# A change to a kernel

A Trainium2 kernel in raw Bass. Each change is traced through the code before it is run; then its result is given, and at the end why.

## The inputs

From the reference program:

~~~python
D_MODEL = 2048
BATCH = 1
SEQ = 256
DEPTH = 1
ALPHA = (2.0 * DEPTH) ** 0.25
BETA = (8.0 * DEPTH) ** -0.25
LN_EPS = 1e-5
RMS_EPS = 1e-6
HG_DK = 128
HG_DV = 128
HG_HEADS = D_MODEL // 128
HG_WIDTH = HG_HEADS * HG_DK
HG_CHUNK = 64
AT_DH = 128
AT_HEADS = D_MODEL // 128
AT_WIDTH = AT_HEADS * AT_DH
KV_RANK = D_MODEL // 8
IDX_HEADS = 16
IDX_DIM = 128
TOPK_MAX = 256
Q_BLOCK = 128
REL_BUCKETS = 32
REL_MAX_DIST = 128
MEM_LEN = 256
MEM_HEADS = 4
MEM_DH = D_MODEL // MEM_HEADS
PEER_HEADS = 8
PEER_NKEYS = 128
PEER_N = PEER_NKEYS * PEER_NKEYS
PEER_DKEY = 256
PEER_TOPK = 16
PEER_BLOCK = 128
IN_SIZES = (HG_WIDTH, HG_WIDTH, HG_WIDTH, HG_WIDTH, AT_WIDTH, KV_RANK, IDX_HEADS * IDX_DIM, IDX_DIM, IDX_HEADS, D_MODEL, D_MODEL)
IN_COLS = sum(IN_SIZES)
kernel_name = 'hgrn2_dsa_peer_gated_hybrid'
_drawn_inputs = setup_inputs
def setup_inputs(seed: int = 0) -> dict:
    key = jax.random.key(seed)
    ks = jax.random.split(key, 32)
    L, D = DEPTH, D_MODEL
    nrm = lambda k, shape, s: jax.random.normal(k, shape, jnp.float32) * s
    return {
        'x': nrm(ks[0], (BATCH, SEQ, D), 1.0),
        'mem': nrm(ks[1], (BATCH, MEM_LEN, D), 1.0),
        'w_in': nrm(ks[2], (L, D, IN_COLS), D ** -0.5),
        'lb_logits': nrm(ks[3], (L + 1, HG_WIDTH), 0.1),
        'hg_norm_g': 1.0 + nrm(ks[4], (L, HG_WIDTH), 0.02),
        'kv_norm_g': 1.0 + nrm(ks[5], (L, KV_RANK), 0.02),
        'ik_norm_g': 1.0 + nrm(ks[6], (L, IDX_DIM), 0.02),
        'ik_norm_b': nrm(ks[7], (L, IDX_DIM), 0.02),
        'w_uk': nrm(ks[8], (L, AT_HEADS, KV_RANK, AT_DH), KV_RANK ** -0.5),
        'w_uv': nrm(ks[9], (L, AT_HEADS, KV_RANK, AT_DH), KV_RANK ** -0.5 * BETA),
        'rel_bias': nrm(ks[10], (REL_BUCKETS, AT_HEADS), 0.5),
        'w_branch_a': nrm(ks[11], (L, HG_WIDTH, D), HG_WIDTH ** -0.5 * BETA),
        'w_branch_b': nrm(ks[12], (L, AT_WIDTH, D), AT_WIDTH ** -0.5 * BETA),
        'w_mix_out': nrm(ks[13], (L, D, D), D ** -0.5 * BETA),
        'ln1_g': 1.0 + nrm(ks[14], (L, D), 0.02),
        'ln1_b': nrm(ks[15], (L, D), 0.02),
        'w_cq': nrm(ks[16], (L, D, D), D ** -0.5),
        'w_ck': nrm(ks[17], (L, D, D), D ** -0.5),
        'w_cv': nrm(ks[18], (L, D, D), D ** -0.5 * BETA),
        'w_co': nrm(ks[19], (L, D, D), D ** -0.5 * BETA),
        'ln2_g': 1.0 + nrm(ks[20], (L, D), 0.02),
        'ln2_b': nrm(ks[21], (L, D), 0.02),
        'w_pq': nrm(ks[22], (L, D, PEER_HEADS * PEER_DKEY), D ** -0.5),
        'peer_keys': nrm(ks[23], (L, PEER_HEADS, 2, PEER_NKEYS, PEER_DKEY // 2), (PEER_DKEY // 2) ** -0.5),
        'peer_u': nrm(ks[24], (L, PEER_N, D), D ** -0.5),
        'peer_v': nrm(ks[25], (L, PEER_N, D), BETA),
        'ln3_g': 1.0 + nrm(ks[26], (L, D), 0.02),
        'ln3_b': nrm(ks[27], (L, D), 0.02),
    }
def setup_inputs(seed=0):
    import zlib
    import numpy as np
    out = dict(_drawn_inputs(seed))
    spreads = {}
    factors = {'hg_norm_g': 5.447,
     'kv_norm_g': 8.0,
     'ik_norm_g': 5.139,
     'ik_norm_b': 6.561,
     'ln3_g': 2.897,
     'ln3_b': 2.826}
    for name, (base, spread) in spreads.items():
        noise = np.random.default_rng([zlib.crc32(name.encode()), seed]).standard_normal(out[name].shape)
        drawn = base * np.exp(spread * noise) if base else spread * noise
        out[name] = jnp.asarray(drawn.astype(out[name].dtype))
    for name, factor in factors.items():
        out[name] = (out[name] * factor).astype(out[name].dtype)
    return out
~~~

## The kernel

This version passes the check below. Parts that the changes do not touch are left out, as marked.

~~~python
import math
from contextlib import ExitStack
import numpy as np
import concourse.bass as bass
from concourse import mybir
F32 = mybir.dt.float32
U32 = mybir.dt.uint32
ALU = mybir.AluOpType
ACT = mybir.ActivationFunctionType
AX = mybir.AxisListType
P = 128
D = 2048
SEQ = 256
TB = SEQ // P
KT = D // P
UN = 256
UPM = D // UN
DEPTH = 1
ALPHA = (2.0 * DEPTH) ** 0.25
# ... lines 20 to 23 left out
CHUNK = 64
# ... lines 25 to 30 left out
MEM_HEADS = 4
MEM_DH = D // MEM_HEADS
PEER_HEADS = 8
NKEYS = 128
PK = 16
NE = PEER_HEADS * PK
BATCH = 4
BATCHES = NE // BATCH
# ... lines 39 to 46 stand in the diff
C_CKV = 5 * D
C_IQ = C_CKV + 256
C_IK = C_IQ + D
# ... lines 50 to 67 left out
PLACE = {(tb, u): tb * UNITS + n for tb in range(TB) for n, u in enumerate(units_of(tb))}
LOADS = len(PLACE)
def stored_at(u):
    for first, kinds, end in ((U_HG, 4, U_CK), (U_GA, 2, U_AQ), (U_AQ, 2, U_WB)):
# ... lines 72 to 75 left out
def steps_in_order():
    order = []
    for tb in range(TB):
# ... lines 79 to 88 left out
        order += [(tb, name, j) for name in ("CQ", "CO") for j in range(4)]
        order += [(tb, "PQ", 0), (tb, "SC", 0), (tb, "PQ", 1)]
        for k in range(2, PEER_HEADS):
            order += [(tb, "PQ", k), (tb, "SC", k - 1)]
# ... lines 93 to 106 stand in the diff
    return 4 // (tb + 1)
K_ID, K_MEAN, K_AMASK, K_RESET, K_CAUS, K_IOTA = 0, 128, 256, 384, 896, 1280
K_ALPHA = 1296
# ... lines 110 to 130 left out
        self.eng, self.sem, self.k = eng, sem, 0
    def link(self, ins):
        ins.then_inc(self.sem, 1)
        self.k += 1
        self.eng.wait_ge(self.sem, self.k)
def trunk_layer(nc, x_tok, x_cols, mem_cols, units, const, hits, rel_bias, lb_logits, hg_norm, ln2_cols, kv_g, ik_g, ik_b,
# ... lines 137 to 139 left out
    with ExitStack() as ctx:
        def sem(name):
            return ctx.enter_context(nc.semaphore(name))
        SIZE = 53200
        arena = ctx.enter_context(nc.sbuf_tensor("arena", [P, SIZE], F32))
        top = [0]
        def take(n):
            top[0] += n
            assert top[0] <= SIZE, top[0]
            return arena[:, top[0] - n:top[0]]
        def inside(region, at, n):
# ... lines 151 to 157 stand in the diff
        scores = take(D)
        picks = take(512)
        ckv_t = take(512)
# ... lines 161 to 164 left out
        gates = [take(NE) for _ in range(TB)]
# ... lines 166 to 168 left out
        i16f = take(32)
        top_s = take(PK)
        pos = take(PK).bitcast(U32)
# ... lines 172 to 180 stand in the diff
        mix_t = oc_t = keys_t = R_M
        ob_t = R_B
        states = H1
        mem_t = inside(rows_area, 0, 4096)
# ... lines 185 to 193 stand in the diff
        ckv, ikw, cn = (inside(R_B, 256 * n, 256) for n in range(3))
        row_kv, row_ikg, row_ikb = inside(R_B, 768, 256), inside(R_B, 1024, 128), inside(R_B, 1152, 128)
        iq = inside(S, 0, 2048)
# ... lines 197 to 210 left out
        diag = inside(S, 0, 4 * P)
        sc2, cand, eq = inside(picks, 0, 256), inside(picks, 256, 256), picks
        ident, mean_m = inside(C, K_ID, P), inside(C, K_MEAN, P)
# ... lines 214 to 219 left out
        mv, mv3 = inside(small, 104, 2), inside(small, 106, 2)
        m8 = inside(small, 108, 8)
        nmax, esum, rec = (inside(small, 116 + 4 * n, 4) for n in range(3))
        eps_ln, eps_rms = inside(small, 128, 1), inside(small, 129, 1)
        rs, rs3 = inside(small, 130, 1), inside(small, 131, 1)
# ... lines 225 to 227 left out
        g8 = inside(small, 176, 8)
        PS = ctx.enter_context(nc.psum_tensor("PS", [P, 8, 512], F32))
        PJ = [PS[:, b, :] for b in range(4)]
        B = [PS[:, 4 + b, :] for b in range(4)]
# ... lines 232 to 242 left out
        proj_done = sem("proj_done")
        evac_done = sem("evac_done")
# ... lines 245 to 262 left out
        ss_done, mv_done, rn_done, cn_done, cn_ps, cn_sb, eps_set, rb_ps, rb_sb = (
            sem(n) for n in ("ss_done", "mv_done", "rn_done", "cn_done", "cn_ps", "cn_sb", "eps_set", "rb_ps", "rb_sb"))
        lbe_done, lbd_done = sem("lbe_done"), sem("lbd_done")
        sidx_ps, relu_sb, acc_done, sel_done = (sem(n) for n in ("sidx_ps", "relu_sb", "acc_done", "sel_done"))
        mixa_done, mixb_done = sem("mixa_done"), sem("mixb_done")
        kv_ps, kv_sb, lg_ps, lg_rd, bias_rd, p_exp, p_ready, pt_ps, pt_sb, ob_ps, ob_sb = (
            sem(n) for n in ("kv_ps", "kv_sb", "lg_ps", "lg_rd", "bias_rd", "p_exp", "p_ready", "pt_ps", "pt_sb", "ob_ps", "ob_sb"))
        z_done, lnv_done, lnr_done, h_done, tr_ps, tr_sb = (
            sem(n) for n in ("z_done", "lnv_done", "lnr_done", "h_done", "tr_ps", "tr_sb"))
        unit_var, ts_ps, ts_sb, tv_sb = (sem(n) for n in ("unit_var", "ts_ps", "ts_sb", "tv_sb"))
        h_final = sem("h_final")
# ... lines 274 to 282 stand in the diff
        @block.sync
        def _(sp):
            def load_unit(tb, u):
                p = PLACE[tb, u]
                if p >= RING:
                    sp.wait_ge(proj_done, p - RING + 1)
                sp.dma_start(W[p % RING], units[stored_at(u)]).then_inc(w_landed[p % RING], 16)
# ... lines 290 to 300 left out
            def load_kept(m):
# ... lines 302 to 305 left out
                there = kv_head[m % 2]
# ... lines 307 to 309 left out
            for n in range(PIECES):
                ks = slice(n * KT // PIECES, (n + 1) * KT // PIECES)
                cols = slice(n * 4096 // PIECES, (n + 1) * 4096 // PIECES)
                sp.dma_start(xt.rearrange("p (k t) -> p k t", k=KT)[:, ks, :], x_block[:, ks, 0:P]).then_inc(x_in[n], 16)
                sp.dma_start(W[0][:, cols], units[U_CKV][:, cols]).then_inc(w_landed[0] if n == PIECES - 1 else w0_in[n], 16)
            for tb in range(TB):
                for u in units_of(tb):
# ... lines 317 to 350 left out
                    if tb == 1 and u == U_MIX + 5:
                        sp.wait_ge(kept_out, 48)
                        for m in range(2):
                            load_kept(m)
                    if tb == 1 and u == U_CQ + 4:
                        sp.wait_ge(h_done, 2)
                        sp.dma_start(ln_g[1], ln_rows[2].partition_broadcast(P)).then_inc(ln_in[1], 16)
                        sp.dma_start(ln_b[1], ln_rows[3].partition_broadcast(P)).then_inc(ln_in[1], 16)
                    if tb == 1 and u in (U_CQ + 6, U_CO):
# ... lines 360 to 367 stand in the diff
                for c in range(4):
                    sp.wait_ge(fin_done, 4 * tb + c + 1)
                    sp.dma_start(out[tb][:, c * 512:(c + 1) * 512], done[:, c * 512:(c + 1) * 512]).then_inc(out_done, 16)
            sp.wait_ge(out_done, 16 * 4 * TB)
        @block.gpsimd
        def _(pool):
            nc.gpsimd.memset(eps_ln, LN_EPS).then_inc(eps_set, 1)
# ... lines 375 to 389 left out
            for n in range(2):
# ... lines 391 to 396 left out
                if n == 0:
                    pool.wait_ge(evac_done, evacuated(0, "CV", UPM - 1))
                    for b in range(2):
                        pool.dma_start(vc_scratch.rearrange("p (m b x) -> p b m x", m=MEM_HEADS, b=2)[:, b],
# ... lines 401 to 437 stand in the diff
            def unit(tb, u, step, at, rows, act_t, width=P, halves=(0, 1), ks=range(KT), inputs=None, cols=UN):
                p, s = PLACE[tb, u], STEP[step]
                w, bank = W[p % RING], PJ[s % 4]
                parts = 2 if not rows or width > P else 1
                for n in [n for n in halves if n < parts]:
                    if n == 0 and ks[0] == 0:
                        if p:
                            pe.wait_ge(w_landed[p % RING], 16 * (p // RING + 1))
# ... lines 446 to 628 left out
            def trunk(tb):
# ... lines 630 to 716 left out
                last = MEM_HEADS - 1
# ... lines 718 to 736 left out
                for k in range(2, PEER_HEADS):
                    queries(tb, k)
                    key_scores(tb, k - 1)
# ... lines 740 to 756 stand in the diff
            fn = nc.scalar.activation
            def mark(ins, s, value):
                ins.then_inc(s, 1)
# ... lines 760 to 775 stand in the diff
                act.wait_ge(proj_done, computed(tb, U_IK))
                bank = bank_of(tb, "S0", 0)
                chain.link(fn(ckv, bank[:, 0:256], ACT.Copy))
# ... lines 779 to 805 left out
            def hg_body(tb, j):
# ... lines 807 to 809 left out
                act.wait_ge(proj_done, computed(tb, u + 1))
                if old:
                    act.wait_ge(f_ready, q)
                elif tb:
                    act.wait_ge(h_final, 1)
# ... lines 815 to 817 left out
                act.wait_ge(proj_done, computed(tb, u + 3))
# ... lines 819 to 826 stand in the diff
                evacuate(tb, "I", j, a_v, bank_of(tb, "I", j))
# ... lines 828 to 830 left out
                else:
                    if tb == 0:
# ... lines 833 to 840 stand in the diff
                bank = bank_of(tb, "G", j)
                mark(fn(a_sg, bank, ACT.Sigmoid), gate_rd, q + 1)
                evacuate(tb, "G", j, a_gr, bank)
                act.wait_ge(f_ready, q + 1)
# ... lines 845 to 859 stand in the diff
                if g >= 2:
                    act.wait_ge(acc_done, g_all - 1)
                mark(fn(relu[g % 2], B[2 + g % 2], ACT.Relu, scale=IDX_DIM ** -0.5), relu_sb, g_all + 1)
            def index_queries(tb, j):
                act.wait_ge(proj_done, computed(tb, U_IQ + 2 * j + 1))
# ... lines 865 to 879 left out
            def exps(tb, g):
# ... lines 881 to 883 left out
                for h in range(n):
                    cols = lg[:, h * width:(h + 1) * width]
# ... lines 886 to 911 left out
            def sparse_body(tb, j):
# ... lines 913 to 920 left out
                for n in range(2):
# ... lines 922 to 926 left out
                        gate_out(1, j)
# ... lines 928 to 934 stand in the diff
                n = tb * 8 + which * 4 + j
# ... lines 936 to 965 left out
            def turned_scaled(tb, q):
                act.wait_ge(ts_ps, 4 * tb + q + 1)
                for k in range(4):
                    f = 4 * q + k
                    ins = fn(h_t[:, f * P:(f + 1) * P], B[q][:, k * P:(k + 1) * P], ACT.Identity,
                             scale=ln2_g[:, f:f + 1], bias=ln2_b[:, f:f + 1])
                ins.then_inc(ts_sb, 1)
            def queries_out(tb, k):
                act.wait_ge(proj_done, computed(tb, U_PQ + k))
                if k >= 2:
                    act.wait_ge(tops_rd, PEER_HEADS * tb + k - 1)
                evacuate(tb, "PQ", k, qp[k % 2], bank_of(tb, "PQ", k)[:, 0:256])
# ... lines 978 to 993 stand in the diff
# ... lines 994 to 1003 left out
                else:
# ... lines 1005 to 1018 stand in the diff
                        act.wait_ge(proj_done, computed(tb, U_GA + 4 * j + 2 * n + 1))
# ... lines 1020 to 1025 left out
                        else:
                            if j >= 2:
                                act.wait_ge(mixa_done, 4 * tb + j - 1)
# ... lines 1029 to 1036 stand in the diff
                    sparse_body(tb, j)
                for g in range(3 * (tb + 1), 4 * (tb + 1)):
                    kv_out(tb, g)
# ... lines 1040 to 1058 stand in the diff
                        act.wait_ge(proj_done, computed(0, U_CV + j))
# ... lines 1060 to 1066 left out
                for m in range(MEM_HEADS):
                    if m:
                        cross_exps(tb, m - 1)
                        cross_turned(tb, m - 1)
# ... lines 1071 to 1088 stand in the diff
                act.wait_ge(ln2c_in, 16)
# ... lines 1090 to 1093 left out
                queries_out(tb, 1)
# ... lines 1095 to 1131 stand in the diff
        @block.vector
        def _(dve):
            chain = Chain(dve, dve_chain)
            v = nc.vector
            link = chain.link
            def mark(ins, s, value):
                ins.then_inc(s, 1)
# ... lines 1139 to 1170 stand in the diff
                link(v.match_replace(rest, vals[:, 0:8], src, TAKEN))
                link(v.max(vals[:, 8:16], rest))
                link(v.max_index(idx[:, 8:16], vals[:, 8:16], rest))
            def choose(tb, k):
                dve.wait_ge(evac_done, evacuated(tb, "SC", k))
                for g in range(2):
                    top16(v16[:, g * PK:(g + 1) * PK], i16[:, g * PK:(g + 1) * PK],
                          scores[:, k * 256 + g * P:k * 256 + (g + 1) * P], sc2[:, g * P:(g + 1) * P])
                link(v.tensor_copy(i16f, i16))
                rows = v16[:, 0:PK].unsqueeze(2).to_broadcast([P, PK, PK])
                other = v16[:, PK:2 * PK].unsqueeze(1).to_broadcast([P, PK, PK])
                link(v.tensor_tensor(cand.rearrange("p (a b) -> p a b", a=PK), rows, other, ALU.add))
                top16(top_s, pos, cand, cand)
                link(v.tensor_scalar(posh[:, 0:PK], pos, 4, None, ALU.logical_shift_right))
                link(v.tensor_scalar(posh[:, PK:2 * PK], pos, PK - 1, None, ALU.bitwise_and))
                link(v.tensor_copy(poshf, posh))
                link(v.tensor_tensor(eq.rearrange("p (r a) -> p r a", a=PK), poshf.unsqueeze(2).to_broadcast([P, 2 * PK, PK]),
                                     C[:, K_IOTA:K_IOTA + PK].unsqueeze(1).to_broadcast([P, 2 * PK, PK]), ALU.is_equal))
                eq4 = eq.rearrange("p (h r a) -> p h r a", h=2, a=PK)
                link(v.tensor_tensor(eq4, eq4, i16f.rearrange("p (h a) -> p h a", h=2).unsqueeze(2).to_broadcast([P, 2, PK, PK]),
                                     ALU.mult))
                link(v.reduce_sum(idxh, eq.rearrange("p (r a) -> p r a", a=PK), AX.X))
                cols = slice(k * PK, (k + 1) * PK)
# ... lines 1194 to 1207 stand in the diff
            mark(v.tensor_tensor(lbr[:, 16:32], lbr[:, 16:32], lbm, ALU.subtract), lbd_done, 1)
            dve.wait_ge(lbe_done, 1)
            link(v.tensor_tensor(lbm, lbr[:, 0:16], lbr[:, 16:32], ALU.add))
# ... lines 1211 to 1213 left out
            def norms(tb):
                dve.wait_ge(evac_done, evacuated(tb, "S0", 0))
# ... lines 1216 to 1223 left out
                cols = ikw[:, 0:P]
# ... lines 1225 to 1232 left out
            def next_states(q):
# ... lines 1234 to 1237 left out
                for g in range(4):
# ... lines 1239 to 1242 left out
                    end = 1024 + g * P + (c + 1) * CHUNK - 1
# ... lines 1244 to 1262 left out
            def hg_body(tb, j):
                q = tb * QUADS + j
                old = j > 0
                dve.wait_ge(evac_done, evacuated(tb, "F", j))
                for g in range(4):
                    cols, h = slice(g * P, (g + 1) * P), 4 * j + g
# ... lines 1269 to 1281 stand in the diff
                dve.wait_ge(evac_done, evacuated(tb, "G", j))
                link(v.tensor_tensor(a_gr, a_gr, a_sg, ALU.mult))
# ... lines 1284 to 1290 stand in the diff
                mid = g3[:, :, CHUNK // 2 - 1:CHUNK // 2].to_broadcast([P, 8, CHUNK])
                end = g3[:, :, CHUNK - 1:CHUNK].to_broadcast([P, 8, CHUNK])
# ... lines 1293 to 1297 left out
                for n, src in enumerate((a_q, a_k, a_q, a_k)):
# ... lines 1299 to 1309 stand in the diff
                lo, hi = in_head(tb, g)
# ... lines 1311 to 1331 left out
            def next_biases(tb, g):
                n, g_all = group(tb), groups_before(tb) + g
                width = 512 // n
                loads = 2 if tb == 0 else 4
# ... lines 1336 to 1367 left out
            def second_norm(tb):
# ... lines 1369 to 1371 left out
                for q in range(4):
                    cols = h_tok[tb][:, q * 512:(q + 1) * 512]
# ... lines 1374 to 1393 left out
            def trunk(tb):
# ... lines 1395 to 1399 left out
                q = QUADS * (tb + 1)
# ... lines 1401 to 1418 stand in the diff
                        mark(v.tensor_tensor(mix_t[:, j * 512:(j + 1) * 512], ga[j % 2], yb[j % 2], ALU.mult), mixa_done, 4 * tb + j + 1)
# ... lines 1420 to 1426 stand in the diff
                    biased(tb, g)
                    normed(tb, g)
# ... lines 1429 to 1477 stand in the diff
                mark(v.bn_aggr(mv3, stats[:, 48:72]), var3_done, tb + 1)
                dve.wait_ge(fin_in, 32)
                for c in range(4):
                    cols = slice(c * 512, (c + 1) * 512)
                    link(v.scalar_tensor_tensor(done[:, cols], parts[c], mv3[:, 0:1], fin_g[:, cols], ALU.subtract, ALU.mult))
                dve.wait_ge(root3_done, tb + 1)
                link(v.reciprocal(rs3, rs3))
                for c in range(4):
# ... lines 1486 to 1498 stand in the diff
    n = w.shape[1] // UN
    return w.reshape(KT, P, n, UN).transpose(2, 1, 0, 3).reshape(n, P, KT * UN)
def kernel(**inputs):
# ... lines 1502 to 1510 left out
    order = [cut(C_CKV, 0), cut(C_IK, 0)]
# ... lines 1512 to 1551 left out
~~~

## The check

Each version is built for the chip and then run in the instruction-level simulator with its race detector on. The run must end, and the outputs must be finite and agree with the reference within bounds. A version can fail by a data race, a semaphore race, a deadlock, NaN or inf, wrong values, a read of memory that it has not written, or a refusal by the build. The simulator fills memory that was never written with NaN and refuses most reads of bytes that still belong to an earlier tile. The race detector takes semaphore waits and drains, with what follows from them, as order. Queue order serves between TensorE's matmuls and transposes, except in the row-tile case below; on another engine it does not order a compute instruction's write after an earlier compute instruction's read, whatever the distance. It also counts as data races, when nothing orders them, two engines on one PSUM bank and 32-partition quadrant, reads included; two matmuls from different row tiles of one tiling mode into one bank and quadrant; and two Pool instructions in which different Q7 cores both read or both write the same 16 partitions, the cores being counted from each operand's start partition. A wait on an engine's compute instruction covers its earlier compute instructions. Most reads of SBUF or PSUM bytes last written under another tensor's name are refused, padding included.

## Change 1, to the kernel above

~~~diff
--- before.py
+++ after.py
@@ -39,8 +39,12 @@
 PIECES = 4
 QUADS = HEADS // 4
 RING = 3
-SLOTS = 3
-WIDE_FROM = NE + PK
+SLOTS = 6
+HALF = 56
+FIRST = 72
+SOON = (NE - FIRST) // 2
+GATED = 112
+LAST = 4
 MASKED = -1e30
 TAKEN = -3e38
 C_HQ, C_HF, C_HI, C_HG, C_AQ = 0, D, 2 * D, 3 * D, 4 * D
@@ -93,14 +97,41 @@
         order.append((tb, "SC", PEER_HEADS - 1))
     return order
 STEP = {s: n for n, s in enumerate(steps_in_order())}
+def on_vector(s):
+    if s < SOON:
+        return True
+    if s % NE >= NE - LAST:
+        return False
+    return s % 2 == 1 if s >= NE + 64 else s % 3 == 2
+def summed_to(s):
+    return sum(on_vector(n) for n in range(s + 1))
+def used_to(s):
+    return s + 1 - summed_to(s)
+def arrivals():
+    order = []
+    for e in range(NE):
+        order.append(("U", e))
+        if e >= FIRST and (e - FIRST) % 2:
+            order.append(("V", (e - FIRST) // 2))
+    late = len(order)
+    order += [("V", SOON + n) for n in range(8)]
+    done = SOON + 8
+    for e in range(NE):
+        order.append(("U", NE + e))
+        upto = SOON + 8 + 7 * (e + 1) // 5
+        order += [("V", s) for s in range(done, upto)]
+        done = upto
+    order += [("V", s) for s in range(done, TB * NE)]
+    return order, late
+ARRIVALS, LATE = arrivals()
 def row_buffers():
-    last, table = [-1] * (SLOTS + 2), []
-    loads = [0] * (SLOTS + 2)
-    for s in range(TB * NE):
-        there = range(SLOTS if s < WIDE_FROM else SLOTS + 2)
-        b = min(there, key=lambda n: last[n])
-        table.append((b, loads[b], last[b]))
-        last[b], loads[b] = s, loads[b] + 1
+    count = SLOTS + 2 * RING
+    held, loads, table = [None] * count, [0] * count, {}
+    taken = [-1] * count
+    for n, row in enumerate(ARRIVALS):
+        b = min(range(SLOTS if n < LATE else count), key=lambda i: taken[i])
+        table[row] = (b, loads[b], held[b])
+        held[b], taken[b], loads[b] = row, n, loads[b] + 1
     return table
 ROWS = row_buffers()
 def group(tb):
@@ -151,7 +182,7 @@
             return region[:, at:at + n]
         w_ring = take(RING * 4096)
         W = [inside(w_ring, 4096 * s, 4096) for s in range(RING)]
-        rows_area = take(2 * SLOTS * D)
+        rows_area = take(SLOTS * D)
         C = take(K_END)
         R_X, R_O, R_M, R_B, H0, H1, acc = (take(D) for _ in range(7))
         S = take(8192)
@@ -172,9 +203,7 @@
         posh = take(2 * PK).bitcast(U32)
         poshf = take(2 * PK)
         idxh = take(2 * PK)
-        dots = [take(BATCH) for _ in range(2)]
-        hg4 = [take(BATCH) for _ in range(2)]
-        gh4 = [take(BATCH) for _ in range(2)]
+        dots = [take(NE) for _ in range(TB)]
         h_tok = [H0, H1]
         xt = R_X
         oh = gate_b = h_t = R_O
@@ -185,9 +214,9 @@
         kc_t = inside(rows_area, 4096, 4096)
         vc_t = inside(rows_area, 8192, 4096)
         table = inside(rows_area, 8192, 1024)
-        u_rows = [inside(rows_area, n * D, D) for n in range(SLOTS)] + [inside(W[1], n * D, D) for n in range(2)]
-        v_rows = [inside(rows_area, (SLOTS + n) * D, D) for n in range(SLOTS)] + [inside(W[2], n * D, D) for n in range(2)]
-        fin_g, fin_b, fin_x = inside(W[0], 0, D), inside(W[0], D, D), R_O
+        rows = [inside(rows_area, n * D, D) for n in range(SLOTS)] + [inside(w_ring, n * D, D) for n in range(2 * RING)]
+        fin_g, fin_b, fin_x = R_M, R_X, R_O
+        sums = [acc, inside(S, 4096, D)]
         a_ex, a_pr = R_M, R_B
         a_sf, a_f, a_g, a_gd, a_gl, a_k, a_q, a_sg = (inside(S, 512 * n, 512) for n in range(8))
         a_v, a_gr, a_t2, a_sq, a_kd, a_at, a_st = (inside(S, 4096 + 512 * n, 512) for n in range(7))
@@ -274,9 +303,9 @@
         cl_ps, cl_rd, ce_done, cp_done, ct_ps, ct_sb, co_ps, co_sb = (
             sem(n) for n in ("cl_ps", "cl_rd", "ce_done", "cp_done", "ct_ps", "ct_sb", "co_ps", "co_sb"))
         chosen, tops_rd, gexp_done, weighed = (sem(n) for n in ("chosen", "tops_rd", "gexp_done", "weighed"))
-        u_in = [sem(f"u_in{n}") for n in range(SLOTS + 2)]
-        v_in = [sem(f"v_in{n}") for n in range(SLOTS + 2)]
+        row_landed = [sem(f"row_landed{n}") for n in range(SLOTS + 2 * RING)]
         dot_done, gelu_done, v_summed, v_used = (sem(n) for n in ("dot_done", "gelu_done", "v_summed", "v_used"))
+        gated, all_summed = sem("gated"), sem("all_summed")
         gh_done, diag_done = sem("gh_done"), sem("diag_done")
         var3_done, root3_done, fin_done = sem("var3_done"), sem("root3_done"), sem("fin_done")
         block = ctx.enter_context(nc.Block())
@@ -360,8 +389,9 @@
                         load_kept(2 if u < U_CO else 3)
                     if u == U_PQ + 2:
                         sp.dma_start(keys_t, keys_cols).then_inc(keys_in, 16)
-            sp.wait_ge(proj_done, LOADS)
+            sp.wait_ge(tops_rd, TB * PEER_HEADS)
             sp.dma_start(fin_g, ln_rows[4].partition_broadcast(P)).then_inc(fin_in, 16)
+            sp.wait_ge(h_final, 2)
             sp.dma_start(fin_b, ln_rows[5].partition_broadcast(P)).then_inc(fin_in, 16)
             for tb in range(TB):
                 done = acc if tb == 0 else fin_x
@@ -401,37 +431,26 @@
                                        vc_t.rearrange("p (b m x) -> p b m x", b=2, m=MEM_HEADS)[:, b]).then_inc(kept_out, 16)
             pool.wait_ge(kept_out, 48)
             pool.wait_ge(co_ps, MEM_HEADS)
-            def row_of(table_rows, s, there, landed):
+            def gather(kind, s):
                 tb, e = divmod(s, NE)
-                b = ROWS[s][0]
+                b, _, before = ROWS[kind, s]
+                if kind == "U" and e % PK == 0:
+                    pool.wait_ge(chosen, s // PK + 1)
+                if before is None:
+                    if b >= SLOTS:
+                        pool.wait_ge(proj_done, LOADS - RING + (b - SLOTS) // 2 + 1)
+                elif before[0] == "U":
+                    pool.wait_ge(dot_done, before[1] + 1)
+                elif on_vector(before[1]):
+                    pool.wait_ge(v_summed, summed_to(before[1]))
+                else:
+                    pool.wait_ge(v_used, used_to(before[1]))
                 nc.gpsimd.indirect_dma_start(
-                    out=there[b], out_offset=None, in_=table_rows,
+                    out=rows[b], out_offset=None, in_=peer_u if kind == "U" else peer_v,
                     in_offset=bass.IndirectOffsetOnAxis(ap=experts[tb][:, e:e + 1], axis=0),
-                ).then_inc(landed[b], 16)
-            def gather_u(s):
-                if s % PK == 0:
-                    pool.wait_ge(chosen, s // PK + 1)
-                before = ROWS[s][2]
-                if before >= 0:
-                    pool.wait_ge(dot_done, before + 1)
-                elif s >= WIDE_FROM:
-                    pool.wait_ge(proj_done, LOADS)
-                row_of(peer_u, s, u_rows, u_in)
-            def gather_v(s):
-                before = ROWS[s][2]
-                if before >= NE:
-                    pool.wait_ge(v_used, before - NE + 1)
-                elif before >= 0:
-                    pool.wait_ge(v_summed, before + 1)
-                elif s >= WIDE_FROM:
-                    pool.wait_ge(proj_done, LOADS)
-                row_of(peer_v, s, v_rows, v_in)
-            for s in range(SLOTS):
-                gather_u(s)
-            for s in range(TB * NE):
-                gather_v(s)
-                if s + SLOTS < TB * NE:
-                    gather_u(s + SLOTS)
+                ).then_inc(row_landed[b], 16)
+            for kind, s in ARRIVALS:
+                gather(kind, s)
         @block.tensor
         def _(pe):
             mm = nc.tensor.matmul
@@ -740,17 +759,24 @@
                 key_scores(tb, PEER_HEADS - 1)
             trunk(0)
             trunk(1)
-            pe.wait_ge(h_final, 2)
-            for c in range(4):
-                mm(B[c], C[:, K_ALPHA:K_ALPHA + P], H1[:, c * 512:(c + 1) * 512], start=True, stop=True, skip_group_check=True)
-            for e in range(NE):
-                b, nth, _ = ROWS[NE + e]
-                pe.wait_ge(diag_done, e + 1)
-                pe.wait_ge(v_in[b], 16 * (nth + 1))
-                for c in range(4):
-                    ins = mm(B[c], diag[:, e % 4 * P:(e % 4 + 1) * P], v_rows[b][:, c * 512:(c + 1) * 512],
-                             start=False, stop=True, skip_group_check=True)
-                ins.then_inc(v_used, 1)
+            pe.wait_ge(evac_done, len(STEP))
+            for s in range(SOON, TB * NE):
+                tb, e = divmod(s, NE)
+                Y = PJ if tb else B
+                if not on_vector(s):
+                    n = used_to(s)
+                    b, nth, _ = ROWS["V", s]
+                    pe.wait_ge(diag_done, n)
+                    pe.wait_ge(row_landed[b], 16 * (nth + 1))
+                    for c in range(4):
+                        ins = mm(Y[c], diag[:, n % 4 * P:(n % 4 + 1) * P], rows[b][:, c * 512:(c + 1) * 512],
+                                 start=s == (SOON, NE)[tb], stop=False, skip_group_check=True)
+                    ins.then_inc(v_used, 1)
+                if e == NE - LAST:
+                    pe.wait_ge(v_summed, summed_to(s))
+                    for c in range(4):
+                        ins = mm(Y[c], ident, sums[tb][:, c * 512:(c + 1) * 512], start=False, stop=False, skip_group_check=True)
+                    ins.then_inc(all_summed, 1)
         @block.scalar
         def _(act):
             chain = Chain(act, act_chain)
@@ -760,16 +786,10 @@
                 act.wait_ge(s, value)
             def evacuate(tb, name, j, dst, src, how=ACT.Copy, scale=1.0):
                 mark(fn(dst, src, how, scale=scale), evac_done, evacuated(tb, name, j))
-            turns = [0]
-            def gelu(b):
-                act.wait_ge(dot_done, BATCH * (b + 1))
-                if b >= 2:
-                    act.wait_ge(v_summed, BATCH * (b - 2) + 1)
-                mark(fn(hg4[b % 2], dots[b % 2], ACT.Gelu), gelu_done, b + 1)
-            def turn():
-                if turns[0] % 2 == 0:
-                    gelu(turns[0] // 2)
-                turns[0] += 1
+            def gelu(n):
+                cols = dots[0][:, 0:HALF] if n == 0 else dots[0][:, HALF:NE]
+                act.wait_ge(dot_done, NE if n else HALF)
+                mark(fn(cols, cols, ACT.Gelu), gelu_done, n + 1)
             def norms(tb):
                 if tb:
                     act.wait_ge(cn_done, 2)
@@ -819,8 +839,6 @@
                 if old:
                     act.wait_ge(qk_ready, q * 4)
                 evacuate(tb, "Q", j, a_q, bank_of(tb, "Q", j))
-                if tb:
-                    turn()
                 act.wait_ge(proj_done, computed(tb, u + 5))
                 if old:
                     act.wait_ge(ot_ps, q)
@@ -833,8 +851,6 @@
                         act.wait_ge(rb_ps, 1)
                         mark(fn(table[0:16, 512:896], B[3][0:16, 0:384], ACT.Copy), rb_sb, 1)
                     turned_keys(tb)
-                if tb:
-                    turn()
                 act.wait_ge(proj_done, computed(tb, u + 7))
                 if old:
                     act.wait_ge(t2_done, q)
@@ -845,15 +861,11 @@
                 mark(fn(a_f, a_f, ACT.Ln), lf_ready, q + 1)
                 if old:
                     mean_roots(q)
-                if tb:
-                    turn()
                 act.wait_ge(g_ready, q + 1)
                 if old:
                     act.wait_ge(st_sb, q)
                 for n, (src, scale) in enumerate(((a_gd, 1.0), (a_gd, -1.0), (a_g, 1.0), (a_gl, 1.0))):
                     mark(fn(a_ex[:, n * 512:(n + 1) * 512], src, ACT.Exp, scale=scale), ex_ready, q * 4 + n + 1)
-                if tb:
-                    turn()
             def relu_out(tb, g):
                 g_all = groups_before(tb) + g
                 act.wait_ge(sidx_ps, g_all + 1)
@@ -928,7 +940,6 @@
                     else:
                         q_out(1, j)
                     attended_out(1, g)
-                    turn()
             def rows_out(tb, name, which, j):
                 u = {"MIX": U_MIX, "CO": U_CO}[name]
                 act.wait_ge(proj_done, computed(tb, u + 2 * j + 1))
@@ -978,16 +989,15 @@
             def scores_out(tb, k):
                 act.wait_ge(tops_rd, PEER_HEADS * tb + k + 1)
                 evacuate(tb, "SC", k, scores[:, k * 256:(k + 1) * 256], bank_of(tb, "SC", k)[:, 0:256])
-            def gate_exps(tb, n):
-                act.wait_ge(chosen, PEER_HEADS * tb + (PEER_HEADS if n else 1))
-                cols = gates[tb][:, PK:NE] if n else gates[tb][:, 0:PK]
-                mark(fn(cols, cols, ACT.Exp), gexp_done, 2 * tb + n + 1)
+            def gate_exps(tb):
+                act.wait_ge(chosen, PEER_HEADS * (tb + 1))
+                mark(fn(gates[tb], gates[tb], ACT.Exp), gexp_done, tb + 1)
             def trunk(tb):
                 norms(tb)
                 for j in range(QUADS):
                     hg_body(tb, j)
                     if (tb, j) == (1, 1):
-                        gate_exps(0, 1)
+                        gate_exps(0)
                 q = QUADS * (tb + 1)
                 if tb == 0:
                     keys_out(0)
@@ -1005,14 +1015,10 @@
                     index_queries(1, 0)
                     decayed_keys(q)
                     index_queries(1, 1)
-                    turn()
                     index_queries(1, 2)
                     squares(q)
-                    turn()
                     index_queries(1, 3)
                     mean_roots(q)
-                    turn()
-                    turn()
                 for j in range(4):
                     for n in range(2):
                         s = 2 * j + n
@@ -1029,8 +1035,8 @@
                             evacuate(tb, "WA", j, yb[j % 2], bank_of(tb, "WA", j))
                         if s < 4 * (tb + 1):
                             relu_out(tb, s)
-                        if tb:
-                            turn()
+                if tb:
+                    gelu(0)
                 q_out(tb, 0)
                 gate_out(tb, 0)
                 for j in range(1, 4):
@@ -1040,19 +1046,13 @@
                     exps(tb, g)
                     probs_out(tb, g)
                     attended_out(tb, g)
-                    if tb:
-                        turn()
                 for j in range(4):
                     act.wait_ge(proj_done, computed(tb, U_WB + 2 * j + 1))
                     if j >= 2:
                         act.wait_ge(mixb_done, 4 * tb + j - 1)
                     evacuate(tb, "WB", j, yb[j % 2], bank_of(tb, "WB", j))
-                    if tb:
-                        turn()
                 for j in range(4):
                     rows_out(tb, "MIX", 0, j)
-                    if tb:
-                        turn()
                 rstd(tb)
                 if tb == 0:
                     for j in range(UPM):
@@ -1071,18 +1071,12 @@
                     cq_out(tb, m)
                     if m:
                         cross_attended(tb, m - 1)
-                        if tb:
-                            turn()
                 last = MEM_HEADS - 1
                 cross_exps(tb, last)
                 cross_turned(tb, last)
                 cross_attended(tb, last)
-                if tb:
-                    turn()
                 for j in range(4):
                     rows_out(tb, "CO", 1, j)
-                    if tb:
-                        turn()
                 load_root()
                 act.wait_ge(lnv_done, 2 * tb + 2)
                 mark(fn(rs, mv[:, 1:2], ACT.Sqrt, bias=eps_ln), lnr_done, 2 * tb + 2)
@@ -1095,37 +1089,34 @@
                 for k in range(2, PEER_HEADS):
                     queries_out(tb, k)
                     scores_out(tb, k - 1)
-                    if k == 2:
-                        gate_exps(tb, 0)
-                    if tb:
-                        turn()
                 scores_out(tb, PEER_HEADS - 1)
             trunk(0)
             trunk(1)
-            while turns[0] < 2 * BATCHES:
-                turn()
-            gate_exps(1, 1)
-            def weigh_rows(e):
-                act.wait_ge(dot_done, NE + e + 1)
-                at = e % 8
-                hg, gh = hg4[at // 4][:, at % 4:at % 4 + 1], gh4[at // 4][:, at % 4:at % 4 + 1]
-                if e < PK:
-                    act.wait_ge(weighed, 3)
-                else:
-                    act.wait_ge(weighed, 4)
-                if e == 0:
-                    act.wait_ge(v_summed, NE)
-                chain.link(fn(hg, dots[at // 4][:, at % 4:at % 4 + 1], ACT.Gelu))
-                mark(fn(gh, gates[1][:, e:e + 1], ACT.Copy, scale=hg), gh_done, e + 1)
-                if e >= 4:
-                    act.wait_ge(v_used, e - 3)
-                mark(fn(diag[:, e % 4 * P:(e % 4 + 1) * P], ident, ACT.Copy, scale=gh), diag_done, e + 1)
-            for e in range(PK):
-                weigh_rows(e)
-            act.wait_ge(var3_done, 1)
-            mark(fn(rs3, mv3[:, 1:2], ACT.Sqrt, bias=eps_ln), root3_done, 1)
-            for e in range(PK, NE):
-                weigh_rows(e)
+            gelu(1)
+            def weigh_row(s):
+                tb, e = divmod(s, NE)
+                gh = gates[tb][:, e:e + 1]
+                if tb:
+                    hg = dots[1][:, e:e + 1]
+                    act.wait_ge(dot_done, s + 1)
+                    chain.link(fn(hg, hg, ACT.Gelu))
+                    mark(fn(gh, gh, ACT.Copy, scale=hg), gh_done, e + 1)
+                if not on_vector(s):
+                    n = used_to(s)
+                    if n > 4:
+                        act.wait_ge(v_used, n - 4)
+                    mark(fn(diag[:, n % 4 * P:(n % 4 + 1) * P], ident, ACT.Copy, scale=gh), diag_done, n)
+            act.wait_ge(gated, 2)
+            for s in range(SOON, NE):
+                if s == GATED:
+                    gate_exps(1)
+                weigh_row(s)
+            act.wait_ge(weighed, 2)
+            for s in range(NE, TB * NE):
+                if s == NE + PK:
+                    act.wait_ge(var3_done, 1)
+                    mark(fn(rs3, mv3[:, 1:2], ACT.Sqrt, bias=eps_ln), root3_done, 1)
+                weigh_row(s)
             load_root()
             act.wait_ge(var3_done, 2)
             mark(fn(rs3, mv3[:, 1:2], ACT.Sqrt, bias=eps_ln), root3_done, 2)
@@ -1139,32 +1130,33 @@
                 dve.wait_ge(s, value)
             def dot(s):
                 tb, e = divmod(s, NE)
-                b, nth, _ = ROWS[s]
-                dve.wait_ge(u_in[b], 16 * (nth + 1))
-                if tb and e >= 8:
-                    dve.wait_ge(gh_done, e - 7)
-                mark(v.tensor_tensor_reduce(u_rows[b], u_rows[b], h_tok[tb], 1.0, 0.0, ALU.mult, ALU.add,
-                                            dots[s % 8 // 4][:, s % 4:s % 4 + 1]), dot_done, s + 1)
-            def dot_batch(n):
-                for e in range(BATCH):
-                    dot(BATCH * n + e)
-            def sum_batch(n):
+                b, nth, _ = ROWS["U", s]
+                dve.wait_ge(row_landed[b], 16 * (nth + 1))
+                mark(v.tensor_tensor_reduce(rows[b], rows[b], h_tok[tb], 1.0, 0.0, ALU.mult, ALU.add, dots[tb][:, e:e + 1]),
+                     dot_done, s + 1)
+            def add_row(s):
+                tb, e = divmod(s, NE)
+                b, nth, _ = ROWS["V", s]
+                if tb:
+                    dve.wait_ge(gh_done, e + 1)
+                dve.wait_ge(row_landed[b], 16 * (nth + 1))
+                mark(v.scalar_tensor_tensor(sums[tb], rows[b], gates[tb][:, e:e + 1], sums[tb], ALU.mult, ALU.add),
+                     v_summed, summed_to(s))
+            def gate(n):
+                cols = slice(HALF, NE) if n else slice(0, HALF)
                 dve.wait_ge(gelu_done, n + 1)
-                gh = gh4[n % 2]
-                link(v.tensor_tensor(gh, gates[0][:, n * BATCH:(n + 1) * BATCH], hg4[n % 2], ALU.mult))
-                for e in range(BATCH):
-                    s = BATCH * n + e
-                    b, nth, _ = ROWS[s]
-                    dve.wait_ge(v_in[b], 16 * (nth + 1))
-                    mark(v.scalar_tensor_tensor(acc, v_rows[b], gh[:, e:e + 1], acc, ALU.mult, ALU.add), v_summed, s + 1)
-            turns = [0]
-            def turn():
-                n, second = divmod(turns[0], 2)
-                if second:
-                    sum_batch(n)
-                else:
-                    dot_batch(n)
-                turns[0] += 1
+                mark(v.tensor_tensor(gates[0][:, cols], gates[0][:, cols], dots[0][:, cols], ALU.mult), gated, n + 1)
+            at = [0]
+            def turn(n):
+                end = min(at[0] + n, LATE)
+                for kind, s in ARRIVALS[at[0]:end]:
+                    if kind == "U":
+                        dot(s)
+                    else:
+                        if s == 0:
+                            gate(0)
+                        add_row(s)
+                at[0] = end
             def top16(vals, idx, src, rest):
                 link(v.max(vals[:, 0:8], src))
                 link(v.max_index(idx[:, 0:8], vals[:, 0:8], src))
@@ -1194,14 +1186,12 @@
                 link(v.tensor_tensor(gates[tb][:, cols], top_s, top_s[:, 0:1].to_broadcast([P, PK]), ALU.subtract))
                 mark(v.scalar_tensor_tensor(experts[tb][:, cols], idxh[:, 0:PK], float(NKEYS), idxh[:, PK:2 * PK],
                                             ALU.mult, ALU.add), chosen, PEER_HEADS * tb + k + 1)
-            def weigh(tb, n):
-                dve.wait_ge(gexp_done, 2 * tb + n + 1)
-                heads = PEER_HEADS - 1 if n else 1
-                cols = (gates[tb][:, PK:NE] if n else gates[tb][:, 0:PK]).rearrange("p (h r) -> p h r", r=PK)
-                link(v.reduce_sum(g8[:, 0:heads], cols, AX.X))
-                link(v.reciprocal(g8[:, 0:heads], g8[:, 0:heads]))
-                mark(v.tensor_tensor(cols, cols, g8[:, 0:heads].unsqueeze(2).to_broadcast([P, heads, PK]), ALU.mult),
-                     weighed, 2 * tb + n + 1)
+            def weigh(tb):
+                dve.wait_ge(gexp_done, tb + 1)
+                cols = gates[tb].rearrange("p (h r) -> p h r", r=PK)
+                link(v.reduce_sum(g8, cols, AX.X))
+                link(v.reciprocal(g8, g8))
+                mark(v.tensor_tensor(cols, cols, g8.unsqueeze(2).to_broadcast([P, PEER_HEADS, PK]), ALU.mult), weighed, tb + 1)
             dve.wait_ge(row_in, 32)
             link(v.tensor_tensor(lbm, lbr[:, 0:16], lbr[:, 16:32], ALU.max))
             link(v.tensor_tensor(lbr[:, 0:16], lbr[:, 0:16], lbm, ALU.subtract))
@@ -1269,13 +1259,13 @@
                     link(v.tensor_scalar(a_f[:, cols], a_sf[:, cols], omlb[:, h:h + 1], lb[:, h:h + 1], ALU.mult, ALU.add))
                 mark(v.tensor_scalar(a_k, a_f, -1.0, 1.0, ALU.mult, ALU.add), f_ready, q + 1)
                 if tb:
-                    turn()
+                    turn(2)
                 if old:
                     masked_scores(q)
                     next_states(q)
                     gated_sums(q)
                 if tb:
-                    turn()
+                    turn(2)
                 if tb and j < 2:
                     choose(0, 4 + 2 * j)
                 dve.wait_ge(gate_rd, q + 1)
@@ -1284,7 +1274,7 @@
                 if old:
                     normed_out(q)
                 if tb:
-                    turn()
+                    turn(2)
                 dve.wait_ge(lf_ready, q + 1)
                 link(v.tensor_tensor_scan(a_g, C[:, K_RESET:K_RESET + 512], a_f, 0.0, ALU.mult, ALU.add))
                 g3 = a_g.rearrange("p (c t) -> p c t", t=CHUNK)
@@ -1299,11 +1289,11 @@
                     mark(v.tensor_tensor(a_pr[:, n * 512:(n + 1) * 512], src, a_ex[:, n * 512:(n + 1) * 512], ALU.mult),
                          qk_ready, q * 4 + n + 1)
                 if tb:
-                    turn()
+                    turn(2)
                 if tb and j < 2:
                     choose(0, 5 + 2 * j)
                 if (tb, j) == (1, 1):
-                    weigh(0, 1)
+                    weigh(0)
             def accumulate_scores(tb, g):
                 n, g_all = group(tb), groups_before(tb) + g
                 width = 512 // n
@@ -1401,18 +1391,18 @@
                 masked_scores(q)
                 next_states(q)
                 if tb:
-                    turn()
+                    turn(4)
                 gated_sums(q)
                 if tb:
-                    turn()
+                    turn(4)
                 normed_out(q)
                 if tb:
-                    turn()
+                    turn(4)
                 for s in range(8):
                     if s < 4 * (tb + 1):
                         accumulate_scores(tb, s)
                     if s == 0 and tb:
-                        turn()
+                        turn(2)
                     if s % 2:
                         j = s // 2
                         dve.wait_ge(evac_done, evacuated(tb, "WA", j))
@@ -1420,7 +1410,7 @@
                     if s == 4 * (tb + 1) - 1:
                         select(tb)
                     if tb:
-                        turn()
+                        turn(2)
                 groups = 4 * (tb + 1)
                 next_biases(tb, 0)
                 for g in range(groups):
@@ -1429,49 +1419,42 @@
                     if g + 1 < groups:
                         next_biases(tb, g + 1)
                     if tb:
-                        turn()
+                        turn(3)
                 for j in range(4):
                     dve.wait_ge(evac_done, evacuated(tb, "WB", j))
                     cols = slice(j * 512, (j + 1) * 512)
                     link(v.tensor_tensor(yb[j % 2], gate_b[:, cols], yb[j % 2], ALU.mult))
                     mark(v.tensor_tensor(mix_t[:, cols], mix_t[:, cols], yb[j % 2], ALU.add), mixb_done, 4 * tb + j + 1)
                     if tb:
-                        turn()
+                        turn(4)
                 dve.wait_ge(xtok_in[tb], 16)
                 for j in range(4):
                     add_residual(tb, "MIX", 0, j)
                     if tb and j < 3:
-                        turn()
+                        turn(4)
                 first_norm(tb)
                 if tb:
-                    turn()
+                    turn(4)
                 for m in range(MEM_HEADS):
                     cross_head(tb, m)
                     if tb:
-                        turn()
+                        turn(3)
                 for j in range(4):
                     add_residual(tb, "CO", 1, j)
                     if tb and j < 3:
-                        turn()
+                        turn(3)
                 second_norm(tb)
+                if tb:
+                    turn(4)
                 choose(tb, 0)
                 final_rows(tb)
+                link(v.tensor_scalar(sums[tb], h_tok[tb], ALPHA, None, ALU.mult))
             trunk(0)
-            link(v.tensor_scalar(acc, H0, ALPHA, None, ALU.mult))
             for k in range(1, 4):
                 choose(0, k)
-            weigh(0, 0)
             trunk(1)
-            turn()
-            for k in range(1, PEER_HEADS):
-                if turns[0] < 2 * BATCHES:
-                    turn()
-                choose(1, k)
-                if k == 1:
-                    weigh(1, 0)
-            while turns[0] < 2 * BATCHES:
-                turn()
-            weigh(1, 1)
+            turn(LATE)
+            gate(1)
             def last_norm(tb, parts, done):
                 for c in range(4):
                     link(v.bn_stats(stats[:, 48 + 6 * c:54 + 6 * c], parts[c]))
@@ -1486,13 +1469,23 @@
                     cols = slice(c * 512, (c + 1) * 512)
                     mark(v.scalar_tensor_tensor(done[:, cols], done[:, cols], rs3, fin_b[:, cols], ALU.mult, ALU.add),
                          fin_done, 4 * tb + c + 1)
-            for e in range(PK):
-                dot(NE + e)
-            last_norm(0, [acc[:, c * 512:(c + 1) * 512] for c in range(4)], acc)
-            for e in range(PK, NE):
-                dot(NE + e)
-            dve.wait_ge(v_used, NE)
-            last_norm(1, B, fin_x)
+            for kind, s in ARRIVALS[LATE:]:
+                if kind == "U":
+                    dot(s)
+                    if s % 8 == 1 and s // 8 - NE // 8 < PEER_HEADS - 1:
+                        choose(1, s // 8 - NE // 8 + 1)
+                else:
+                    if s == GATED + 8:
+                        weigh(1)
+                    if s == NE + PK:
+                        dve.wait_ge(all_summed, 1)
+                        dve.wait_ge(v_used, used_to(NE - 1))
+                        last_norm(0, B, acc)
+                    if on_vector(s):
+                        add_row(s)
+            dve.wait_ge(all_summed, 2)
+            dve.wait_ge(v_used, used_to(TB * NE - 1))
+            last_norm(1, PJ, fin_x)
 def columns(a):
     return a.reshape(a.shape[0], KT, P).transpose(2, 1, 0).reshape(P, KT * a.shape[0])
 def as_units(w):
~~~

### Trace

1. Hunks in order.
 - Constants: SLOTS 6, HALF 56, FIRST 72, SOON 28, GATED 112, LAST 4.
 - `on_vector`, `summed_to`, `used_to`, `arrivals`, and `row_buffers` over 6+6 buffers.
 - `rows_area` 6*D (12288 words, as before); `dots` becomes two [P,128]; `hg4`, `gh4` go.
 - `rows` joins the area and all of `w_ring`; `fin_g`/`fin_b` move to R_M/R_X; `sums` = acc and S[4096:6144].
 - Semaphores `row_landed`, `gated`, `all_summed` come in.
 - SP: new waits before the final loads. Pool: one `gather` list.
 - PE: tb 0 expert sums in B, tb 1 in PJ, plus an identity add of `sums`.
 - ACT: `turn` removed, `gelu(0/1)`, `gate_exps(tb)`, `weigh_row`.
 - DVE: `add_row`, `gate`, `turn(n)`, `weigh(tb)`, late loop, `last_norm` from B then PJ.

2. Arrival list. U0..U127, with V0 after U73 and V27 after U127, so LATE = 128+28 = 156. Then V28..V35; then U128+e with V up to 36+7(e+1)//5, reaching 215 at e=127; then V215..V255. Every row appears once. Buffers: n%6 while n<156; the next six, V28..V33, take b=6..11, because their `taken` is -1.

3. Expert indices for V rows: only U rows wait on `chosen`. V128 needs 7(e+1)//5 > 92, so e=66; U192 has already waited chosen 13, which covers head 0 of tb 1. At the end of the loop V214 (head 5) follows U255, which waited for chosen 16. Queue position plus those waits supplies the indices.

4. Does DVE reach what ACT waits for? Turns in trunk(1): 4 quads of 8 make 32, then 12 gives 44, then 2+16 gives 62. `gelu(0)` wants dot_done 56, reached at s=4 of that loop. All the ACT work the loop needs (relu, WA) is issued before `gelu(0)`. The total by second_norm is 62+24+16+12+4+12+9+4 = 143. V0 is arrival 74, inside the attention turns, and its `gate(0)` wants gelu_done 1, already issued by ACT. No cycle appears here.

5. Late choices: `s % 8 == 1` at s=129,137,...,177 runs choose(1,1)..choose(1,7). Pool needs chosen 10 for U144, and choose(1,1) stands at U129. ACT at s=112 runs `gate_exps(1)` on chosen 16, given at U177 (e=49), when V has passed only 103. DVE `weigh(1)` at V120 then has gexp_done 2 coming. This chain moves forward.

6. First norm: DVE at V144 waits all_summed 1 and used_to(127), both from PE rows before it. ACT takes var3 at the same s=144, and `root3_done` 1 follows. B is read only after PE's last tb 0 matmul, while PE has moved on to PJ. Different banks, ordered by `v_used`.

7. `diag`: the first PE row has n=1. ACT waits `v_used` n-4 before reusing slot n%4, and PE waits `diag_done` n. The ring of four is covered. `sums[0]` is read by PE at s=124 after `v_summed` = summed_to(124). The last four rows of each half are never on vector, so nothing is added later.

8. In-place gelu: `gelu(0)` touches columns 0:56 of dots[0] while DVE writes columns from 56 on. `gate(0)` waits gelu_done 1; `gate(1)` waits 2. For tb 1 each column waits dot_done s+1, the chain links gelu before the Copy, and `weighed` 2 covers gates[1].

9. Ring reuse: `proj_done, LOADS - RING + (b - SLOTS) // 2 + 1`. Buffers 6 and 7 lie in W[0] and wait for LOADS-2 steps. Unit p sits in W[p % 3], so this is the right wait only if LOADS is a multiple of 3. `units_of` and UNITS are left out. A count from the model's widths (66 projection units, 64 others, less 16 CK/CV units in tb 1) suggests 244, whose last W[0] unit would be 243, needing proj_done 244. That would be a race, but the hidden lines decide it: the up-projection weights may or may not ride the ring.

10. `fin_g` in R_M waits on all 16 key-score completions, if `tops_rd` is what PE raises, as scores_out suggests. `fin_b` in R_X waits h_final 2. Other users of R_X are partly left out; nothing printed contradicts it.

11. PSUM flags on PE: `start=s == (SOON, NE)[tb]`, within `if not on_vector(s)`. For tb 0: on_vector(28) has 28 < 28 false, 28 not in the last four, 28 % 3 = 1, so false. PE takes row 28 with start=True and all four B banks are opened.

12. For tb 1 the start needs s == 128 on PE. on_vector(128): not below 28; 128 % 128 = 0, not ≥ 124; 128 ≥ 192 false, so the test is 128 % 3 == 2, and 128 = 126+2. It is true, so row 128 goes to DVE. PE's first tb 1 row is 129 (129 % 3 = 0), with start False. No matmul into PJ in tb 1's sum has start=True, the identity add included (`start=False`).

13. What is in PJ then? The projection steps use `PJ[s % 4]`, the last being PQ and SC of the last heads; ACT reads columns 0:256 of them. `pe.wait_ge(evac_done, len(STEP))` only lets the reads finish. The Trainium skill's PSUM page states that a matmul without the first flag adds where the written bit is set, and that other engines' reads and writes never clear the bits. So where the written bits are still set, in columns 128:256 of each bank, the old queries and key scores stay and the expert sums add onto them. Printed lines contain no clear of PJ.

14. Size: the leftovers are finite and order one, in 128 columns of each bank, beside h*ALPHA plus the expert sum. `last_norm(1, PJ, fin_x)` normalises this, so mean, variance and those columns of out[1] all shift visibly. tb 0 is untouched.

15. Weighing. The missing start for tb 1 is certain on every schedule and follows from printed arithmetic. The W[0] wait is a possible data race that would be met earlier, but it hangs on an unseen unit count. No deadlock, unwritten read or illegal operand was found. The forecast is finite but wrong values in the second token block, with the ring race as the main alternative.

Verdict before the run: it gives wrong values (chance of passing: 4 in 100).

### Result

The version failed with a data race.

~~~text
RaceCondition: Single-core race (core 0)
WRITE(arena) without proper synchronization with prior op WRITE(arena) that updates w_landed0 to 1312, but this WRITE only waited on w_landed0 >= 1296. Both are SDMA packets (numbered per (queue, engine) ring, over the whole run, in the order their producers registered them): prior is packets on HWDGE queue of SP (qSPDynamicHW) engines 0,1,2,3,4,5,6,7,8,9,10,11,12,13,14,15 (#298 on engine 0); current is packets on SWDGE queue 0 (qPoolDynamic) engines 0,1,2,3,4,5,6,7,8,9,10,11,12,13,14,15 (#174 on engine 0): different DMA queues, and nothing but a waited semaphore orders packets across queues.  [cut]
Prior Instruction I-620 :  SP DMACopy wait:S[proj_done]>=241 out=[dt.float32@arena_set:[[53200, 128], [1, 4096]]] in=[dt.float32@units_set+67633152:[[4096, 128], [1, 4096]]] queue=qSPDynamicHW mode=Copy oob_is_err=True cce_op=AluOpType.bypass single_packet=False ant_dge_precooked=True  update:S[w_landed0]+=16
Current Instruction I-1300 :  PL DMACopy out=[dt.float32@arena_set:[[53200, 128], [1, 2048]]] in=[dt.float32@peer_v_set:[[2048, 16384], [1, 2048]], dt.uint32@arena_set+52444:[[53200, 128], [1, 1]], R[Pool_last_index_1298]] queue=qPoolDynamic mode=Copy oob_is_err=True cce_op=AluOpType.bypass single_packet=False ant_dge_precooked=False  update:S[row_landed6]+=16
~~~

## Trying a fix

Step 9's ring race: I-620 raises w_landed0 to 1312 = 82 × 16, so unit 243 is W[0]'s last; I-1300, into buffer 6, is covered only to 1296. Each slot needs its own last unit. Step 12 holds too, and step 13 where the written bit is set: PJ needs a start at row 129.

~~~diff
--- before.py
+++ after.py
@@ -439,5 +439,5 @@
                 if before is None:
                     if b >= SLOTS:
-                        pool.wait_ge(proj_done, LOADS - RING + (b - SLOTS) // 2 + 1)
+                        pool.wait_ge(proj_done, LOADS - (LOADS - 1 - (b - SLOTS) // 2) % RING)
                 elif before[0] == "U":
                     pool.wait_ge(dot_done, before[1] + 1)
@@ -771,5 +771,5 @@
                     for c in range(4):
                         ins = mm(Y[c], diag[:, n % 4 * P:(n % 4 + 1) * P], rows[b][:, c * 512:(c + 1) * 512],
-                                 start=s == (SOON, NE)[tb], stop=False, skip_group_check=True)
+                                 start=n in (1, used_to(NE - 1) + 1), stop=False, skip_group_check=True)
                     ins.then_inc(v_used, 1)
                 if e == NE - LAST:
~~~

With 244 loads, likely from step 9, the new waits are 244, 242 and 243, each the last use of W[0], W[1] and W[2]. Earlier arrivals do not use the ring, so no cycle follows. The start now falls on rows 28 and 129, the first on PE in each half. The remaining risk lies in unseen users of S, R_X and R_M, whose regions now hold sums and final rows. Chance of passing: 77 in 100.

The patched version passed the check.

The run confirms that the two hunks together pass; the patched version was not run on a chip. The first hunk cures the reported race by matching each wait to its slot. The other was not tested alone. With 244 loads, gathers into `W[0]` now wait for `proj_done` 244 where they waited for 242. Pool's removed `proj_done, LOADS` wait would also do. The 244 in the forecast rests on left-out lines, but 244 or 245 loads both give `W[0]` a wait of 244.

## Why change 1 failed

The Trainium skill's DMA page gives the rule: the writes of two DMAs on different queues are ordered only through a waited completion semaphore, here by PE's wait for `w_landed` and Pool's wait for `proj_done`. Before the change, Pool waited for `proj_done` at `LOADS` before any gather into the ring. The second fault's rule is that an accumulation's first matmul in a bank needs the start flag when the bank holds old nonzero data, or it adds to that data wherever the written bit is set. A chip could be harmed, since weights or an expert row may be overwritten. That is not run.

The trace in hindsight. Step 9 found the place and the number: last `W[0]` unit 243, needing `proj_done` 244, "That would be a race". It then set the count aside because `units_of` was not printed, and step 15 ranked the wrong values first, although a race there is met earlier.

The printed widths give 66 projection units, and eight matrices of `UPM` = 8 give 64. Twice 130, less 16 for CK and CV in the second block, is 244, which is not a multiple of `RING` = 3. Assigning `LOADS - RING + slot + 1` to slots assumes that it is.

Steps 11 and 12 hold as arithmetic: `on_vector(128)` is true, so `start=s == (SOON, NE)[tb]` never fires for `PJ`. The patched version has `start=n in (1, used_to(NE - 1) + 1)` instead. That fault alone was not run.

Step 3 has a slip: the wait for `chosen` 16 stands at U240, not U255.

To carry over. When a change reuses ring slots after their last load, compute for each slot the largest load index with that remainder and compare it with the wait; the formula `LOADS - RING + slot + 1` gives every slot its last unit only when the total is a multiple of the ring size. A wait for the whole total is always enough.
